# A change to a kernel

A Trainium2 kernel in raw Bass for eight cores. Each change is traced through the code before it is run; then its result is given, and at the end why.

## The inputs

From the reference program:

~~~python
D_MODEL = 1024
BATCH = 4
SEQ = 4096
DEPTH = 1
CHUNK = 64
N_META = 16
Q_BLOCK = 128
D_CONV = 512
CONV_WIDTH = 31
N_HEADS = 8
QK_NOPE = 64
QK_ROPE = 32
V_HEAD = 64
D_ATTN = N_HEADS * V_HEAD
Q_LORA = 384
KV_LORA = 256
ROPE_THETA = 10000.0
D_MIX = D_CONV + D_ATTN
D_IN = 2 * D_CONV + Q_LORA + KV_LORA + QK_ROPE
D_FF = 2816
FFN_CONV_WIDTH = 3
EPS = 1e-6
NEG = -1e30
def setup_inputs(seed: int = 0) -> dict:
    key = jax.random.key(seed)
    ks = jax.random.split(key, 24)
    f32 = jnp.float32
    def nrm(k, shape, scale):
        return jax.random.normal(k, shape, f32) * scale
    def gain(k, shape):
        return 1.0 + 0.02 * jax.random.normal(k, shape, f32)
    L = DEPTH
    return {
        'x': jax.random.normal(ks[0], (BATCH, SEQ, D_MODEL), f32),
        'meta_tokens': nrm(ks[1], (N_META, D_MODEL), 1.0),
        'mix_norm_g': gain(ks[2], (L, D_MODEL)),
        'w_in': nrm(ks[3], (L, D_MODEL, D_IN), D_MODEL ** -0.5),
        'q_norm_g': gain(ks[4], (L, Q_LORA)),
        'w_uq': nrm(ks[5], (L, Q_LORA, N_HEADS * (QK_NOPE + QK_ROPE)), Q_LORA ** -0.5),
        'kv_norm_g': gain(ks[6], (L, KV_LORA)),
        'w_ukv': nrm(ks[7], (L, KV_LORA, N_HEADS * (QK_NOPE + V_HEAD)), KV_LORA ** -0.5),
        'conv_w': nrm(ks[8], (L, CONV_WIDTH, D_CONV), CONV_WIDTH ** -0.5),
        'conv_b': nrm(ks[9], (L, D_CONV), 0.02),
        'conv_ln_g': gain(ks[10], (L, D_CONV)),
        'conv_ln_b': nrm(ks[11], (L, D_CONV), 0.02),
        'conv_out_g': gain(ks[12], (L, D_CONV)),
        'attn_out_g': gain(ks[13], (L, D_ATTN)),
        'w_out': nrm(ks[14], (L, D_MIX, D_MODEL), D_MIX ** -0.5),
        'ffn_norm_g': gain(ks[15], (L, D_MODEL)),
        'w_ffn_up': nrm(ks[16], (L, D_MODEL, 2 * D_FF), D_MODEL ** -0.5),
        'ffn_conv_w': nrm(ks[17], (L, FFN_CONV_WIDTH, 2 * D_FF), FFN_CONV_WIDTH ** -0.5),
        'ffn_conv_b': nrm(ks[18], (L, 2 * D_FF), 0.02),
        'w_ffn_down': nrm(ks[19], (L, D_FF, D_MODEL), D_FF ** -0.5),
        'final_norm_g': gain(ks[20], (D_MODEL,)),
    }
~~~

## The kernel

This version passes the check below. Parts that the changes do not touch are left out, as marked.

~~~python
import numpy as np
import ml_dtypes
from contextlib import ExitStack
import concourse.bass as bass
import concourse.mybir as mybir
from concourse.bass_utils import run_bass_kernel_spmd
F32 = mybir.dt.float32
BF = mybir.dt.bfloat16
AF = mybir.ActivationFunctionType
ALU = mybir.AluOpType
D = 1024
SEG = 512
SEGW = SEG + 2
NQ = 4 * SEGW
HALO = 32
NOWN = 2048
NPRE = 2048
NMETA = 16
NK = NPRE + NMETA + NOWN
KOWN = NPRE + NMETA
EPS = 1e-6
SCALE = 96 ** -0.5
NEGM = -30000.0
V_GOUT = 0
V_CB = 8
V_LG = V_CB + 16
V_LB = V_LG + 16
V_FW = V_LB + 16
V_FB = V_FW + 132
NV = V_FB + 44
class Arena:
    def __init__(self, nc, lo=16512, hi=229344):
        self.nc = nc
        self.lo = lo
        self.hi = hi
        self.n = 0
    def _size(self, shape, dt):
        n = 1
        for x in shape[1:]:
            n *= x
        b = n * (2 if dt == BF else 4)
        return (b + 31) // 32 * 32
    def up(self, name, shape, dt=F32):
        sz = self._size(shape, dt)
        off = self.lo
        self.lo += sz
        assert self.lo <= self.hi, ("SBUF overflow", name, self.lo, self.hi)
        self.n += 1
        return self.nc.alloc_sbuf_tensor_at("%s_%d" % (name, self.n), list(shape), dt, offset=off)
    def down(self, name, shape, dt=F32):
        sz = self._size(shape, dt)
        self.hi -= sz
        assert self.lo <= self.hi, ("SBUF overflow", name, self.lo, self.hi)
        self.n += 1
        return self.nc.alloc_sbuf_tensor_at("%s_%d" % (name, self.n), list(shape), dt, offset=self.hi)
def blocks_of(n, bs=128):
    return [(r, min(bs, n - r)) for r in range(0, n, bs)]
def build():
    nc = bass.Bass("TRN2", target_bir_lowering=False)
    es = ExitStack()
    def dram(name, shape, dt=F32, out=False):
        return nc.dram_tensor(name, list(shape), dt, kind="ExternalOutput" if out else "ExternalInput")
# ... lines 63 to 70 left out
    maskq_d = dram("maskq", [17, NQ], BF)
    ident_d = dram("ident", [128, 128], BF)
    cpat_d = dram("cpat", [128, 164], BF)
    wtab_d = dram("wtab", [128, 16, 36])
# ... lines 75 to 88 left out
    h1_d = nc.dram_tensor("h1_spill", [NOWN, D], F32, kind="Internal")
    A = Arena(nc)
    ident = A.up("ident", [128, 128], BF)
    cpat = A.up("cpat", [128, 164], BF)
    identf = A.up("identf", [128, 128])
# ... lines 94 to 97 left out
    stat1 = A.up("stat1", [128, 34 * 3])
    statu = A.up("statu", [128, 50 * 3])
    statc = A.up("statc", [128, 3, 34])
    statf = A.up("statf", [128, 18 * 3])
# ... lines 102 to 109 left out
    ps = es.enter_context(nc.psum_tensor("ps", [128, 8, 512], F32))
    psb = ps.bitcast(BF)
    mark_persist = A.lo
    ckvnT = A.up("ckvnT", [128, 2, NK], BF)
    mark_krot = A.lo
    krotT = A.up("krotT", [32, NK], BF)
    A.lo = mark_krot
    ropeq = A.up("ropeq", [128, 4, SEGW])
# ... lines 118 to 124 left out
    R = A.up("R", [128, 16, 4, 136], BF)
    def rg(g):
        return g % 4 * 4 + g // 4
    mark_R = A.lo
    T = A.up("T", [128, 16, 36, 32], BF)
# ... lines 130 to 141 left out
    junk = A.up("junk", [128, D], BF)
    junku = A.up("junku", [128, 384], BF)
    nbs = [A.up("nb%d" % i, [128, D], BF) for i in range(2)]
    nTs = [A.up("nT%d" % i, [128, 8, 512], BF) for i in range(3)]
    latkv = [A.up("latkv%d" % i, [128, 256], BF) for i in range(2)]
    latq = [A.up("latq%d" % i, [128, 384], BF) for i in range(2)]
    krot_sb = [A.up("krotsb%d" % i, [128, 32], BF) for i in range(2)]
    rtmp = A.up("rtmp", [128, 4, 16])
    sig_sb = [A.up("sig%d" % i, [128, 512]) for i in range(2)]
# ... lines 151 to 155 left out
    NX = len(xts)
# ... lines 157 to 212 left out
    def sem(name):
        return es.enter_context(nc.semaphore(name))
    def other_block(n):
        return (xp_d, n * 128, 128, "other", n, n * 128, None, n, None)
    def own_block(n):
        return (xw_d, n * 128, 128, "own", n, KOWN + n * 128, n * 128, 17 + n, 1 + n)
# ... lines 219 to 236 left out
    def units_of(b):
        return [n for n in (kv_at.get(b), q_at.get(b)) if n is not None]
    at_block = {(blk[3], blk[4]): b for b, blk in enumerate(B1)}
    NT_SLOT = [0, 1, 2, 1]
    GL = []
# ... lines 242 to 248 left out
    GLU_OF_SEG = [4, 8, 12, 20]
    GLU_OF_HALO = 16
    NWGLU = [4, 6, 7, 9, 10, 12, 13, 15]
    def nT_of(b):
        _, _, nb, kind, n = B1[b][:5]
        if kind == "own":
            return nTs[NT_SLOT[n // 4]][:, :, n % 4 * 128:n % 4 * 128 + nb]
        if kind == "halo":
            return nTs[0][:, :, 0:nb]
        return nTp[n % 2][:, :, 0:nb]
    def nT_readers(b):
        _, _, _, kind, n = B1[b][:5]
        if kind == "other" and n >= 2:
            return units_of(at_block["other", n - 2])[-1] + 1, 0
        if kind == "halo":
            return units_of(at_block["own", 3])[-1] + 1, 4
        if (kind, n) == ("own", 12):
            return units_of(at_block["own", 7])[-1] + 1, 8
        return 0, 0
    def on_dve(b):
        return b < 14 and b % 2 == 1
    def n_dve(b):
        return sum(on_dve(x) for x in range(b))
    def n_act(b):
        return b - n_dve(b)
# ... lines 274 to 298 left out
    s_plat = sem("lat_product")
    s_usq = sem("lat_squared")
    s_ume = sem("lat_mean_eps")
    s_urc = sem("lat_rstd")
    s_rope = sem("krot_parts")
    s_lat = sem("lat_normed")
    s_pltr = sem("lat_transposed")
    s_latT = sem("latT_copied")
    s_pglu = sem("glu_product")
    s_sig = sem("glu_sigmoid")
    s_glu = sem("glu_done")
    END1 = [(s_nT, n_act(NB1)), (s_nTb, n_dve(NB1)), (s_latT, NU1), (s_lat, NU1), (s_glu, 20), (s_pltr, NU1), (s_pglu, 20), (s_nb, NB1)]
    CU = [(s, v) for s in range(3) for v in range(4)] + [(3, -1)] + [(3, v) for v in range(4)]
    STAT_AFTER = {5: 0, 9: 1, 12: 2}
    TURN_AFTER = {7: 0, 11: 1, 14: 2}
    s_ysp = sem("conv_squared_pool")
    def on_pool(x):
        return CU[x][1] in (1, 3)
    def squares(x, pool):
        return sum(on_pool(y) == pool for y in range(x + 1))
    def slot_free(s, v):
        return (4 * s + v - 6) // 4 + 1
# ... lines 321 to 342 left out
    def last_conv_unit(s):
        return max(x for x, cu in enumerate(CU) if cu[0] == s)
    def tok_cols(tile, halo, kc, k, r):
        return halo[:, kc, :] if k < 0 else tile[:, kc, k * SEG + r:k * SEG + r + 128]
# ... lines 347 to 354 left out
    def key_unit(pr, c0, eng):
        return ("K", pr, c0, NMETA if c0 == NPRE else SEG, eng)
    def value_unit(pr, i):
        return ("V", pr, v_sets[i], NMETA if i == 4 else 128, "dve")
    def query_unit(h, k):
        return ("Q", h, k, 8 if k < 0 else SEG, "dve")
# ... lines 361 to 384 left out
    def evictions(un):
        return 1 if un[0] in ("V", "S", "N") or (un[0] == "Q" and un[2] < 0) else 2 if un[0] == "K" else 3
# ... lines 387 to 399 left out
    def slot_units(h, k):
        return [x for x in attention_units(h) if x[2] == k]
    def slot_supply(pr, h, k, eng):
        return [key_unit(pr, k * SEG, eng), query_unit(h, k), key_unit(pr, KOWN + k * SEG, eng), value_unit(pr, k), value_unit(pr, 5 + k)]
# ... lines 404 to 457 left out
    NG, NE = len(gidx), len(eidx)
    bank7_before = {u: bank7[i - 1] for i, u in enumerate(bank7) if i >= 1}
    def needed(un):
        _, h, k, grp, first, last = un
        tiles = {(m[0] // SEG * SEG if m[0] < NPRE else NPRE if m[0] == NPRE else KOWN + (m[0] - KOWN) // SEG * SEG) for m in grp}
        us = [supply_of[("K", h // 2, c0)] for c0 in tiles] + [supply_of[("Q", h, k)]]
        return (max([act_at[x] for x in us if x in act_at], default=0), max([kv_at3[x] for x in us if x in kv_at3], default=0),
                max(q_at3[x] for x in us if x in q_at3))
    def needed_values(un):
        return max(kv_at3[supply_of[("V", un[1] // 2, m[2] if un[0] == "H" else m[3])]] for m in un[3])
# ... lines 468 to 482 left out
    NSP = [5, 6, 5]
    NPROD = len(nprod_at)
    DOWN_BANK = [4, 0, 2, 6]
    def up_bank(m):
        return 2 * ((m + 1) % 3)
    UPU = [(j, k) for j in range(22) for k in range(4)]
# ... lines 489 to 524 left out
    def sp_phases(e, s, n0, count):
        if n0 == 0:
            e.wait_ge(s_glu, GLU_OF_SEG[s])
        for n in range(n0, n0 + count):
            f, gm = n // 4, n % 4
            e.dma_start(R[f * 32:f * 32 + 32, 4 * gm:4 * gm + 4, s, 8:136], uT[gm * 32:gm * 32 + 32, :, s, f, :]).then_inc(s_rel[s], 16)
    def sp_program(e):
        e.dma_start(xts[0][:], xp_d.ap()[0:128, :]).then_inc(s_x[0], 16)
        e.dma_start(gin[:], gin_d.ap()).then_inc(s_gin, 16)
        e.dma_start(ident[:], ident_d.ap()).then_inc(s_ident, 16)
        for b, (src, row, nb, kind, n, kcol, wcol, ck, cq) in enumerate(B1):
            if b >= NX:
                e.wait_ge(s_nb, b - NX + 1)
            if b >= 1:
                e.dma_start(xts[b % NX][:nb], src.ap()[row:row + nb, :]).then_inc(s_x[b % NX], 16)
            if b == 2:
                e.dma_start(gkv[:], gkv_d.ap()).then_inc(s_gains, 16)
# ... lines 542 to 562 left out
        for i in range(4):
            e.dma_start(KTs[i][64:96, :], krotT[:, :]).then_inc(s_msk, 16)
            for (r0, r1) in ((0, 16), (16, 17)):
                e.dma_start(KTs[i][96 + r0:96 + r1, :], maskk_d.ap()[r0:r1, :]).then_inc(s_msk, 16)
# ... lines 567 to 627 left out
    def pool_root(e, s):
        e.wait_ge(s_var, s + 1 if s < 3 else 5)
        if s == 3:
            e.tensor_tensor(lnh[:, 8:12], lnh[:, 4:8], mhalf[0:4, 0:1].broadcast_to([4, 4]), ALU.pow).then_inc(s_lrh, 1)
            e.wait_ge(s_lrh, 1)
        e.tensor_tensor(lns[:, 8:12], lns[:, 4:8], mhalf[:, 0:1].broadcast_to([128, 4]), ALU.pow).then_inc(s_lrs, 1)
        e.wait_ge(s_lrs, s + 1)
    def pool_program(e):
# ... lines 636 to 639 left out
        for t in range(STEPS1):
            b = t - 6
            if 0 <= b < NB1:
                nb = B1[b][2]
                for n in units_of(b):
                    e.wait_ge(s_usq, n + 1)
                    e.tensor_scalar(statu[:nb, 3 * n + 1:3 * n + 2], statu[:nb, 3 * n:3 * n + 1], EPS, None, ALU.add).then_inc(s_ume, 1)
                    e.wait_ge(s_ume, n + 1)
                    e.tensor_tensor(statu[:nb, 3 * n + 2:3 * n + 3], statu[:nb, 3 * n + 1:3 * n + 2], mhalf[:nb, 0:1], ALU.pow).then_inc(s_urc, 1)
            b = t - 1
            if 0 <= b < NB1:
# ... lines 651 to 686 left out
        for u in sorted(list(q_at3) + [s_at[s] - 10.5 for s in s_at] + [s_at[3] + 2.5, min(gidx) + 0.25]):
# ... lines 688 to 711 left out
            QT = QTs[h % 4]
# ... lines 713 to 733 left out
            e.wait_ge(s, v)
        for t in range(NF1 + 4):
            n = t
            if n < NF1:
                nb = F1B[n][2]
                e.wait_ge(s_oms, n + 1)
                e.tensor_tensor(statc[:nb, 2, 17 + n:18 + n], statc[:nb, 1, 17 + n:18 + n], mhalf[:nb, 0:1], ALU.pow).then_inc(s_orstd, 1)
            n = t - 3
            if 0 <= n < NF1:
                nb = F1B[n][2]
                e.wait_ge(s_hms, n + 1)
                e.tensor_tensor(statf[:nb, 3 * n + 2:3 * n + 3], statf[:nb, 3 * n + 1:3 * n + 2], mhalf[:nb, 0:1], ALU.pow).then_inc(s_hrc, 1)
        for m in range(88):
            j, k = UPU[m]
            if k == 0:
                if j == 0:
                    e.wait_ge(s_pmix, 2 * NF1)
                    for i in range(3):
                        e.wait_ge(s_spill[i], 64 * NSP[i])
                    e.wait_ge(s_pn2, NF1)
                    e.wait_ge(s_hsq, NF1)
                e.dma_start(wdn[:, j, :], wdn_d.ap()[:, j, :], max_dma_last_dim=8192).then_inc(s_wdn, 16)
            e.wait_ge(s_sg, m + 1)
            e.wait_ge(s_tap, 4 * m + 4)
            e.tensor_tensor(actT[:, j, k, 0:SEG - 2], sgs[m % 2][:, 0:SEG - 2], accs[m % 3][1][:, 2:SEG], ALU.mult).then_inc(s_act, 1)
            if k == 3 and j + 4 < 22:
                e.wait_ge(s_pux, j + 1)
                e.dma_start(wups[j % 4][:], wup_d.ap()[j + 4], max_dma_last_dim=8192).then_inc(s_wup[j % 4], 16)
        for n in range(16):
            e.wait_ge(s_dms, n + 1)
            e.tensor_tensor(statd[:, 3 * n + 2:3 * n + 3], statd[:, 3 * n + 1:3 * n + 2], mhalf[:, 0:1], ALU.pow).then_inc(s_drc, 1)
    def pe_stage1(e):
        e.wait_ge(s_ident, 16)
        glu_at = {gl[5]: m for m, gl in enumerate(GL)}
        for t in range(STEPS1):
            b = t - 7
            if 0 <= b < NB1:
                nb = B1[b][2]
                for n in units_of(b):
                    _, kind, k = U1[n]
                    tb = 2 + n % 2
                    e.wait_ge(s_lat, n + 1)
                    if n >= 2:
                        e.wait_ge(s_latT, n - 1)
                    if kind == "kv":
                        e.transpose(psb[:, tb, 0:nb], latkv[k % 2][:nb, 0:128], ident[:nb, :nb])
                        e.transpose(psb[:, tb, 128:128 + nb], latkv[k % 2][:nb, 128:256], ident[:nb, :nb])
                        e.transpose(psb[0:32, tb, 256:256 + nb], krot_sb[k % 2][:nb, 0:32], ident[:nb, :nb]).then_inc(s_pltr, 1)
                    else:
                        e.transpose(psb[:, tb, 0:nb], latq[k % 2][:nb, 0:128], ident[:nb, :nb])
                        e.transpose(psb[:, tb, 128:128 + nb], latq[k % 2][:nb, 128:256], ident[:nb, :nb])
                        e.transpose(psb[:, tb, 256:256 + nb], latq[k % 2][:nb, 256:384], ident[:nb, :nb]).then_inc(s_pltr, 1)
            if t in glu_at:
                m = glu_at[t]
                nT, last, i, k, ntok, _ = GL[m]
                e.wait_ge(s_nT, n_act(last + 1))
                e.wait_ge(s_nTb, n_dve(last + 1))
                if m == 0:
                    e.wait_ge(s_wglu, 128)
                if m >= 1:
                    e.wait_ge(s_glu, m)
                for kc in range(8):
                    e.matmul(ps[:, 6, 0:ntok], win[:, kc, i * 128:(i + 1) * 128], nT[:, kc, 0:ntok], start=(kc == 0), stop=(kc == 7))
                for kc in range(8):
                    mm = e.matmul(ps[:, 7, 0:ntok], win[:, kc, 512 + i * 128:512 + (i + 1) * 128], nT[:, kc, 0:ntok], start=(kc == 0), stop=(kc == 7))
                mm.then_inc(s_pglu, 1)
                if m >= 17:
                    pe_conv_unit(e, m - 17)
            b = t - 5
            if 0 <= b < NB1:
                nb, nT = B1[b][2], nT_of(b)
                if b == 0:
                    e.wait_ge(s_wkv, 16)
                if on_dve(b):
                    e.wait_ge(s_nTb, n_dve(b + 1))
                else:
                    e.wait_ge(s_nT, n_act(b + 1))
                for n in units_of(b):
                    _, kind, k = U1[n]
                    bank = 4 + n % 2
                    if n >= 2:
                        e.wait_ge(s_lat, n - 1)
                    if kind == "q" and k == 0:
                        e.wait_ge(s_wq, 16)
                    lo, w = (1408, 288) if kind == "kv" else (1024, 384)
                    for kc in range(8):
                        mm = e.matmul(ps[:nb, bank, 0:w], nT[:, kc, :], win[:, kc, lo:lo + w], start=(kc == 0), stop=(kc == 7))
                    mm.then_inc(s_plat, 1)
            b = t - 3
            if 0 <= b < NB1:
                nb = B1[b][2]
                e.wait_ge(s_nb, b + 1)
                if b >= 2:
                    if on_dve(b - 2):
                        e.wait_ge(s_nTb, n_dve(b - 1))
                    else:
                        e.wait_ge(s_nT, n_act(b - 1))
                for kc in range(8):
                    mm = e.transpose(psb[:, b % 2, kc * 128:kc * 128 + nb], nbs[b % 2][:nb, kc * 128:(kc + 1) * 128], ident[:nb, :nb])
                mm.then_inc(s_ptr, 1)
    def pe_conv_unit(e, x):
        s, v = CU[x]
        if x == 0:
            e.wait_ge(s_nT, n_act(NB1))
            e.wait_ge(s_nTb, n_dve(NB1))
            e.wait_ge(s_relh, 16 * 16)
        if x == 2:
            e.wait_ge(s_latT, NU1)
        if x == 4:
            e.wait_ge(s_lat, NU1)
        if v == 0:
            e.wait_ge(s_rel[s], 16 * 16)
        if s == 0:
            e.wait_ge(s_T, 4 * v + 4)
        if x >= 5:
            e.wait_ge(s_y, x - 4)
        if v < 0:
            for g in range(16):
                for m in range(1, 9):
                    mm = e.matmul(ps[:, x % 5, g * 4:g * 4 + 4], T[:, g, 4 * m:4 * m + 4, :].rearrange("p a b -> p (a b)"), R[:, rg(g), :, m - 1],
                                  start=(g == 0 and m == 1), stop=(m == 8), skip_group_check=True)
        else:
            for gi in range(4):
                g = 4 * v + gi
                for m in range(9):
                    mm = e.matmul(ps[:, x % 5, gi * 128:gi * 128 + 128], T[:, g, 4 * m:4 * m + 4, :].rearrange("p a b -> p (a b)"), R[:, rg(g), s, m:m + 128],
                                  start=(gi == 0 and m == 0), stop=(m == 8), skip_group_check=True)
        mm.then_inc(s_pcv, 1)
    def pe_stats(e, s):
        x = last_conv_unit(s)
        e.wait_ge(s_ybf, x + 1)
        e.wait_ge(s_ysq, squares(x, False))
        e.wait_ge(s_ysp, squares(x, True))
        if s >= 1:
            e.wait_ge(s_wm, s)
            e.wait_ge(s_var, s)
        for (c0, full, halo) in ((0, ybf, ybh), (4, ysq, ysh)):
            for g in range(16):
                mm = e.matmul(ps[:, 6, c0:c0 + 4], full[:, (4 * s + g // 4) % 6, g % 4, :], phase_mean, start=(c0 == 0 and g == 0), stop=(g == 15), skip_group_check=True)
            if s == 3:
                for g in range(16):
                    mm = e.matmul(ps[0:4, 6, 8 + c0:12 + c0], halo[:, g, :], phase_mean, start=False, stop=(g == 15), skip_group_check=True)
        mm.then_inc(s_pstat, 1)
    def pe_turn(e, s):
        e.wait_ge(s_wm, s + 1 if s < 3 else 5)
        e.wait_ge(s_wr, s + 1)
        e.wait_ge(s_idf, 1)
        for z in range(2):
            mm = e.transpose(ps[:, 7, 132 * z:132 * z + 128], wide[:, z, :], identf[:])
            if s == 3:
                mm = e.transpose(ps[:, 7, 132 * z + 128:132 * z + 132], wideh[:, z, :], identf[0:4, 0:4])
        return mm
# ... lines 886 to 899 left out
    def pe_attention(e):
# ... lines 901 to 903 left out
        for t in range(len(U3) + 4):
            u = t
            if u in nprod_at:
                un = U3[u]
                if u in slot:
                    r = slot[u]
                    bank = 2 * (r % 3)
                    if r >= 3:
                        v = slot_user[r - 3]
# ... lines 913 to 916 left out
                else:
                    bank = 7
                    if u not in bank7_before:
                        e.wait_ge(s_mr, 3)
# ... lines 921 to 926 left out
                if un[0] == "K":
                    _, pr, c0, n, eng = un
                    for kc in range(2):
                        mm = e.matmul(ps[:, bank, 0:n], wk[:, kc, pr * 128:(pr + 1) * 128], ckvnT[:, kc, c0:c0 + n], start=(kc == 0), stop=(kc == 1))
                    mm.then_inc(s_prod, 1)
                elif un[0] == "V":
                    _, pr, vs, nk, eng = un
                    for i, bi in enumerate(vs):
                        for kc in range(2):
                            mm = e.matmul(ps[:nk, bank, i * 128:(i + 1) * 128], ckvnT[:, kc, v_cols[bi]:v_cols[bi] + nk], wv[:, kc, pr * 128:(pr + 1) * 128],
                                          start=(i == 0 and kc == 0), stop=(kc == 1), skip_group_check=True)
                    mm.then_inc(s_prod, 1)
# ... lines 939 to 949 left out
                else:
                    _, h, k, n, eng = un
                    for kc in range(3):
                        qin = cqnH[:, kc, :] if k < 0 else cqnT[:, kc, k * SEG:(k + 1) * SEG]
                        mm = e.matmul(ps[:, bank, 0:n], wuq[:, kc, h, :], qin, start=(kc == 0), stop=(kc == 2))
                    mm.then_inc(s_prod, 1)
            elif u in gidx:
# ... lines 957 to 968 left out
                KT, QT = KTs[h % 4], QTs[h % 4]
# ... lines 970 to 1019 left out
    def pe_mix(e):
# ... lines 1021 to 1023 left out
        for t in range(NF1 + 4):
            n = t
            if n < NF1:
# ... lines 1027 to 1029 left out
                for i in range(4):
                    src = ohal[:, i * 128:(i + 1) * 128] if n == 0 else otok[:, n - 1, i * 128:(i + 1) * 128]
                    mm = e.transpose(psb[:, 7, i * 128:i * 128 + nb], src, ident[:nb, :nb])
                mm.then_inc(s_potr, 1)
            n = t - 2
# ... lines 1035 to 1048 left out
            if 0 <= n < NF1:
# ... lines 1050 to 1053 left out
                for kc in range(8):
                    mm = e.transpose(psb[:, 6, kc * 128:kc * 128 + nb], n2s[n % 2][:nb, kc * 128:(kc + 1) * 128], ident[:nb, :nb])
                mm.then_inc(s_pn2, 1)
            if t >= NF1 + 1:
                pe_up_unit(e, t - NF1 - 1)
    def pe_up(e):
        for m in range(3, 88):
            pe_up_unit(e, m)
# ... lines 1062 to 1074 left out
                    mm = e.matmul(ps[:, b0 + z, :], wups[j % 4][:, kc, z * 128:(z + 1) * 128], nT2[:, kc, k, 0:SEG], start=(kc == 0), stop=(kc == 7))
            mm.then_inc(s_pup, 1)
            if k == 3:
                for z in range(2):
                    for kc in range(8):
                        mm = e.matmul(ps[:, 6 + z, j * 16:(j + 1) * 16], wups[j % 4][:, kc, z * 128:(z + 1) * 128], nT2[:, kc, :, SEG - 2:SEG + 2],
                                      start=(j == 0 and kc == 0), stop=(kc == 7), skip_group_check=True)
                mm.then_inc(s_pux, 1)
    def pe_down(e):
        e.wait_ge(s_wdn, 16 * 22)
        for n in range(16):
            b0 = DOWN_BANK[n % 4]
            if n % 4 == 0:
                e.wait_ge(s_act, 85 + n // 4)
            if n == 3:
                e.wait_ge(s_ext, 13)
            if n < 3:
                e.wait_ge(s_tap, 4 * (86 + n))
            if n >= 4:
                e.wait_ge(s_dadd, 2 * (n - 3))
            k, r = n // 4, (n % 4) * 128
            for half in range(2):
                for j in range(22):
                    mm = e.matmul(ps[:, b0 + half, :], actT[:, j, k, r:r + 128], wdn[:, j, half * 512:(half + 1) * 512], start=(j == 0), stop=(j == 21))
                if n == 15 or half == 1:
                    mm.then_inc(s_pdn, 1)
    def pe_program(e):
        pe_stage1(e)
        pe_stage2(e)
        pe_attention(e)
        pe_mix(e)
        pe_up(e)
        pe_down(e)
    def act_stage1(e):
        glu_at = {gl[5] + 1: m for m, gl in enumerate(GL)}
        for t in range(STEPS1):
            b = t - 8
            if 0 <= b < NB1:
                nb, kcol, wcol = B1[b][2], B1[b][5], B1[b][6]
                for n in units_of(b):
                    tb = 2 + n % 2
                    e.wait_ge(s_pltr, n + 1)
                    if U1[n][1] == "kv":
                        src = psb[:, tb, 0:256].rearrange("p (k t) -> p k t", k=2)[:, :, 0:nb]
                        e.activation(ckvnT[:, :, kcol:kcol + nb], src, AF.Copy)
                        e.activation(krotT[0:32, kcol:kcol + nb], psb[0:32, tb, 256:256 + nb], AF.Copy).then_inc(s_latT, 1)
                    else:
                        if wcol == -1:
                            src = psb[:, tb, 0:384].rearrange("p (k f s n) -> p k s f n", k=3, f=4, s=4)[:, :, :, 2:4, 7]
                            e.activation(cqnH[:].rearrange("p k (s t) -> p k s t", s=4), src, AF.Copy).then_inc(s_latT, 1)
                        else:
                            src = psb[:, tb, 0:384].rearrange("p (k t) -> p k t", k=3)
                            e.activation(cqnT[:, :, wcol:wcol + nb], src, AF.Copy).then_inc(s_latT, 1)
            if t in glu_at:
                m = glu_at[t]
                ntok = GL[m][4]
                e.wait_ge(s_pglu, m + 1)
                if m >= 2:
                    e.wait_ge(s_glu, m - 1)
                e.activation(sig_sb[m % 2][:, 0:ntok], ps[:, 7, 0:ntok], AF.Sigmoid).then_inc(s_sig, 1)
            b = t - 6
            if 0 <= b < NB1:
                nb = B1[b][2]
                for n in units_of(b):
                    w = 256 if U1[n][1] == "kv" else 384
                    e.wait_ge(s_plat, n + 1)
                    if n >= 1:
                        e.wait_ge(s_usq, n)
                    e.activation(junku[:nb, 0:w], ps[:nb, 4 + n % 2, 0:w], AF.Square, scale=w ** -0.5, accum_out=statu[:nb, 3 * n + 0:3 * n + 1]).then_inc(s_usq, 1)
            b = t - 4
            if 0 <= b < NB1 and not on_dve(b):
                nb = B1[b][2]
                e.wait_ge(s_ptr, b + 1)
                lat_done, glu_done = nT_readers(b)
                if lat_done:
                    e.wait_ge(s_plat, lat_done)
                if glu_done:
                    e.wait_ge(s_pglu, glu_done)
                src = psb[:, b % 2, :].rearrange("p (k t) -> p k t", k=8)[:, :, 0:nb]
                e.activation(nT_of(b), src, AF.Copy).then_inc(s_nT, 1)
            b = t - 1
            if 0 <= b < NB1:
                nb = B1[b][2]
                e.wait_ge(s_x[b % NX], 16 * (b // NX + 1))
                if b >= 1:
                    e.wait_ge(s_xsq, b)
                e.activation(junk[:nb], xts[b % NX][:nb], AF.Square, scale=D ** -0.5, accum_out=stat1[:nb, 3 * b + 0:3 * b + 1]).then_inc(s_xsq, 1)
    def act_square_unit(e, x):
        s, v = CU[x]
        if v >= 0 and 4 * s + v >= 6:
            e.wait_ge(s_pstat, slot_free(s, v))
        e.wait_ge(s_y, x + 1)
        if v < 0:
            e.activation(ysh[:], ys[s][:, :, 128:132], AF.Square).then_inc(s_ysq, 1)
        else:
            e.activation(ysq[:, (4 * s + v) % 6, :, :], ys[s][:, 4 * v:4 * v + 4, 0:128], AF.Square).then_inc(s_ysq, 1)
    def act_swish(e, s):
        for g in range(16):
            if g % 8 == 0:
                e.wait_ge(s_t2, 2 * s + g // 8 + 1)
            e.activation(R[:, rg(g), s, 8:136], ys[s][:, g, 0:128], AF.Silu, bias=vecs[:, V_LB + g:V_LB + g + 1],
                         scale=vecs[:, V_LG + g:V_LG + g + 1]).then_inc(s_sw, 1)
        if s == 3:
            e.wait_ge(s_hz, 2)
            e.activation(swHp[:], ys[s][:, :, 128:132], AF.Silu).then_inc(s_swh, 1)
    def act_stage2(e):
        for (s, v) in END1:
            e.wait_ge(s, v)
        e.wait_ge(s_vecs, 16)
# ... lines 1184 to 1194 left out
    def act_attention(e):
        for u, un in enumerate(U3):
# ... lines 1197 to 1200 left out
            if u in act_at:
                _, pr, c0, n, eng = un
                e.wait_ge(s_prod, nprod_at[u])
                for i in range(2):
                    ev = e.activation(KTs[2 * pr % 4 + i][0:64, c0:c0 + n], ps[64 * i:64 * i + 64, 2 * (slot[u] % 3), 0:n], AF.Copy)
                ev.then_inc(s_pact, 1)
                continue
# ... lines 1208 to 1213 left out
            if kind == "H":
                if h >= 1:
                    e.wait_ge(s_pv, pv_halo[h - 1])
                e.activation(PTh[:].rearrange("p b c -> p (b c)")[:, 0:232], ps[:, b0, 0:232], AF.Exp, scale=SCALE).then_inc(s_exp, 1)
            else:
                w = grp[-1][5] + SEG - grp[-1][4]
                nk = max(m[1] for m in grp)
                if g >= 3:
                    e.wait_ge(s_pv, g - 2)
                e.activation(PTs[g % 3][:nk, 0:w], ps[:nk, b0:b0 + 2, :].rearrange("p b c -> p (b c)")[:, 0:w], AF.Exp, scale=SCALE).then_inc(s_exp, 1)
    def act_mix(e):
        for (s, v) in END3:
            e.wait_ge(s, v)
        for t in range(NF1 + 4):
            n = t
            if n < NF1:
                nb = F1B[n][2]
                src = ohal[:, :] if n == 0 else otok[:, n - 1, :]
                if n >= 1:
                    e.wait_ge(s_osq, n)
                e.activation(junko[:nb], src, AF.Square, scale=512 ** -0.5, accum_out=statc[:nb, 0, 17 + n:18 + n]).then_inc(s_osq, 1)
                e.wait_ge(s_osq, n + 1)
                e.activation(statc[:nb, 1, 17 + n:18 + n], statc[:nb, 0, 17 + n:18 + n], AF.Identity, bias=EPS).then_inc(s_oms, 1)
            n = t - 4
            if 0 <= n < NF1:
                nb = F1B[n][2]
                e.wait_ge(s_pn2, n + 1)
                src = psb[:, 6, :].rearrange("p (k t) -> p k t", k=8)
                k, r, nb = F1B[n]
                if n == 0:
                    for hh in range(2):
                        n8 = src[:, 4 * hh:4 * hh + 4, 0:8].rearrange("p h (k c) -> p h k c", c=2)
                        if hh == 0:
                            e.activation(nT2[:, 0:4, :, 0:2], n8, AF.Copy)
                        else:
                            e.activation(nT2[:, 4:8, :, 0:2], n8, AF.Copy).then_inc(s_nT2, 1)
                else:
                    for hh in range(2):
                        ev = e.activation(nT2[:, 4 * hh:4 * hh + 4, k, 2 + r:2 + r + 128].rearrange("c k (n f) -> c k f n", f=4),
                                          src[:, 4 * hh:4 * hh + 4, 0:128].rearrange("c k (f n) -> c k f n", f=4), AF.Copy)
                    ev.then_inc(s_nT2, 1)
            n = t - 2
            if 0 <= n < NF1:
                nb = F1B[n][2]
                e.wait_ge(s_h, 4 * n + 4)
                e.activation(junk5[:nb], h1s[n % 3][:nb], AF.Square, accum_out=statf[:nb, 3 * n:3 * n + 1]).then_inc(s_hsq, 1)
                e.wait_ge(s_hsq, n + 1)
                e.activation(statf[:nb, 3 * n + 1:3 * n + 2], statf[:nb, 3 * n:3 * n + 1], AF.Identity, bias=EPS, scale=1.0 / D).then_inc(s_hms, 1)
    def act_up(e):
        e.wait_ge(s_pmix, 2 * NF1)
        for t in range(88 + 3):
            m = t - 1
            if 0 <= m < 88:
# ... lines 1267 to 1270 left out
                for z in range(2):
                    cc = j + 22 * z
                    e.activation(accs[m % 3][z][:], ps[:, up_bank(m) + z, :], AF.Identity,
                                 bias=vecs[:, V_FB + cc:V_FB + cc + 1], scale=vecs[:, V_FW + cc * 3 + 2:V_FW + cc * 3 + 3]).then_inc(s_acc, 1)
            m = t - 2
            if 0 <= m < 88:
# ... lines 1277 to 1282 left out
    def act_down(e):
        for n in range(15):
            e.wait_ge(s_dadd, 2 * n + 2)
            e.activation(junk6[:], h1r[n % 3][:], AF.Square, accum_out=statd[:, 3 * n:3 * n + 1]).then_inc(s_dsq, 1)
            e.wait_ge(s_dsq, n + 1)
            e.activation(statd[:, 3 * n + 1:3 * n + 2], statd[:, 3 * n:3 * n + 1], AF.Identity, bias=EPS, scale=1.0 / D).then_inc(s_dms, 1)
        e.wait_ge(s_dadd, 31)
        e.activation(junk6[:, 0:512], h1r[0][:, 0:512], AF.Square, accum_out=statd[:, 48:49]).then_inc(s_dsq, 1)
        e.wait_ge(s_dsq, 16)
        e.activation(statd[:, 49:50], statd[:, 48:49], AF.Identity, bias=EPS, scale=1.0 / D).then_inc(s_dhalf, 1)
        e.wait_ge(s_dadd, 32)
        e.activation(junk6[:, 512:1024], h1r[0][:, 512:1024], AF.Square, accum_out=statd[:, 45:46]).then_inc(s_dsq, 1)
        e.wait_ge(s_dsq, 17)
        e.wait_ge(s_dhalf, 1)
        e.activation(statd[:, 46:47], statd[:, 45:46], AF.Identity, bias=statd[:, 49:50], scale=1.0 / D).then_inc(s_dms, 1)
    def act_program(e):
        act_stage1(e)
        act_stage2(e)
        act_attention(e)
        act_mix(e)
        act_up(e)
        act_down(e)
    def dve_stage1(e):
        e.wait_ge(s_ident, 16)
        e.tensor_copy(identf[:], ident[:]).then_inc(s_idf, 1)
        glu_at = {gl[5] + 1: m for m, gl in enumerate(GL)}
        for t in range(STEPS1):
            if t in glu_at:
                m = glu_at[t]
                _, _, i, k, ntok, _ = GL[m]
                e.wait_ge(s_sig, m + 1)
                if k < 0:
                    e.tensor_tensor(uTh[:, :, i, :, :].rearrange("c f s n -> c f (s n)"), ps[:, 6, 0:128].rearrange("c (f x) -> c f x", f=4),
                                    sig_sb[m % 2][:, 0:128].rearrange("c (f x) -> c f x", f=4), ALU.mult).then_inc(s_glu, 1)
                else:
                    e.tensor_tensor(uT[:, i, k, :, :].rearrange("c f (r n) -> c r f n", r=4),
                                    ps[:, 6, 0:512].rearrange("c (r f n) -> c r f n", r=4, f=4),
                                    sig_sb[m % 2][:, 0:512].rearrange("c (r f n) -> c r f n", r=4, f=4), ALU.mult).then_inc(s_glu, 1)
            b = t - 6
            if 0 <= b < NB1:
                nb, ck, cq = B1[b][2], B1[b][7], B1[b][8]
                for n in units_of(b):
                    _, kind, k = U1[n]
                    bank = 4 + n % 2
                    if n == 0:
                        e.wait_ge(s_gains, 16 * 2)
                    e.wait_ge(s_urc, n + 1)
                    if kind == "kv":
                        if k >= 2:
                            e.wait_ge(s_pltr, kv_order[k - 2] + 1)
                        x1 = ps[:nb, bank, 256:272]
                        x2 = ps[:nb, bank, 272:288]
                        cos = csk[:nb, ck, 0:16]
                        sin = csk[:nb, ck, 16:32]
                        kr = krot_sb[k % 2]
                        e.tensor_tensor(rtmp[:nb, 0, :], x1, cos, ALU.mult).then_inc(s_rope, 1)
                        e.tensor_tensor(rtmp[:nb, 1, :], x2, sin, ALU.mult).then_inc(s_rope, 1)
                        e.wait_ge(s_rope, 6 * k + 2)
                        e.tensor_tensor(kr[:nb, 0:16], rtmp[:nb, 0, :], rtmp[:nb, 1, :], ALU.subtract).then_inc(s_rope, 1)
                        e.tensor_tensor(rtmp[:nb, 2, :], x2, cos, ALU.mult).then_inc(s_rope, 1)
                        e.tensor_tensor(rtmp[:nb, 3, :], x1, sin, ALU.mult).then_inc(s_rope, 1)
                        e.wait_ge(s_rope, 6 * k + 5)
                        e.tensor_tensor(kr[:nb, 16:32], rtmp[:nb, 2, :], rtmp[:nb, 3, :], ALU.add).then_inc(s_rope, 1)
                        e.scalar_tensor_tensor(latkv[k % 2][:nb, 0:256], ps[:nb, bank, 0:256], statu[:nb, 3 * n + 2:3 * n + 3], gkv[:nb], ALU.mult, ALU.mult).then_inc(s_lat, 1)
                    else:
                        if k == 0:
                            e.wait_ge(s_gq, 16)
                        if k >= 2:
                            e.wait_ge(s_pltr, q_order[k - 2] + 1)
                        e.scalar_tensor_tensor(latq[k % 2][:nb, 0:384], ps[:nb, bank, 0:384], statu[:nb, 3 * n + 2:3 * n + 3], gq[:nb], ALU.mult, ALU.mult).then_inc(s_lat, 1)
            b = t - 4
            if 0 <= b < NB1 and on_dve(b):
                nb = B1[b][2]
                e.wait_ge(s_ptr, b + 1)
                src = psb[:, b % 2, :].rearrange("p (k t) -> p k t", k=8)[:, :, 0:nb]
                e.tensor_copy(nT_of(b), src).then_inc(s_nTb, 1)
            b = t - 2
            if 0 <= b < NB1:
                nb = B1[b][2]
                if b == 0:
                    e.wait_ge(s_gin, 16)
                e.wait_ge(s_xrc, b + 1)
                if b >= 2:
                    e.wait_ge(s_ptr, b - 1)
                e.scalar_tensor_tensor(nbs[b % 2][:nb], xts[b % NX][:nb], stat1[:nb, 3 * b + 2:3 * b + 3], gin[:nb], ALU.mult, ALU.mult).then_inc(s_nb, 1)
            if t == 19:
                e.wait_ge(s_wtab, 16)
                e.wait_ge(s_cpat, 16)
            if t == 36:
                e.wait_ge(s_plat, units_of(at_block["other", 16])[-1] + 1)
            if 19 <= t < 33 or t in (36, 37):
                g = t - 19 if t < 33 else t - 22
                e.tensor_tensor(T[:, g, :, :], chan_eye.unsqueeze(1).broadcast_to([128, 36, 32]),
                                wtab[:, g, :].unsqueeze(2).broadcast_to([128, 36, 32]), ALU.mult).then_inc(s_T, 1)
    def dve_variance(e, s):
        e.wait_ge(s_pstat, s + 1)
        if s >= 1:
            e.wait_ge(s_pex, s)
            e.wait_ge(s_lrs, s)
        if s == 3:
            e.tensor_copy(wideh[:, 0, :].rearrange("p (f c) -> p f c", c=32), ps[0:4, 6, 8:12].unsqueeze(2).broadcast_to([4, 4, 32])).then_inc(s_wm, 1)
            e.wait_ge(s_wm, 4)
            e.tensor_tensor(lnh[:, 0:4], ps[0:4, 6, 8:12], wideh[:, 0, 0:128:32], ALU.mult).then_inc(s_v1, 1)
            e.wait_ge(s_v1, 4)
            e.scalar_tensor_tensor(lnh[:, 4:8], ps[0:4, 6, 12:16], EPS, lnh[:, 0:4], ALU.add, ALU.subtract).then_inc(s_var, 1)
        e.tensor_copy(wide[:, 0, :].rearrange("p (f c) -> p f c", c=32), ps[:, 6, 0:4].unsqueeze(2).broadcast_to([128, 4, 32])).then_inc(s_wm, 1)
        e.wait_ge(s_wm, s + 1 if s < 3 else 5)
        e.tensor_tensor(lns[:, 0:4], ps[:, 6, 0:4], wide[:, 0, 0:128:32], ALU.mult).then_inc(s_v1, 1)
        e.wait_ge(s_v1, s + 1 if s < 3 else 5)
        e.scalar_tensor_tensor(lns[:, 4:8], ps[:, 6, 4:8], EPS, lns[:, 0:4], ALU.add, ALU.subtract).then_inc(s_var, 1)
    def dve_widen(e, s):
        e.wait_ge(s_lrs, s + 1)
        if s == 3:
            e.wait_ge(s_lrh, 1)
            e.tensor_copy(wideh[:, 1, :].rearrange("p (f c) -> p f c", c=32), lnh[:, 8:12].unsqueeze(2).broadcast_to([4, 4, 32]))
        e.tensor_copy(wide[:, 1, :].rearrange("p (f c) -> p f c", c=32), lns[:, 8:12].unsqueeze(2).broadcast_to([128, 4, 32])).then_inc(s_wr, 1)
    def dve_turned(e, s):
        w = 132 if s == 3 else 128
        if s >= 1:
            e.wait_ge(s_t1, 2 * s)
            e.wait_ge(s_t2, 2 * s)
        return e.tensor_copy(mr[:, :, 0:w], ps[:, 7, 0:264].rearrange("p (z n) -> p z n", z=2)[:, :, 0:w])
    def dve_centre(e, s):
        w = 132 if s == 3 else 128
        if s < 3:
            e.wait_ge(s_mr, s + 1)
        e.wait_ge(s_ysq, squares(last_conv_unit(s), False))
        e.wait_ge(s_ysp, squares(last_conv_unit(s), True))
        e.wait_ge(s_ybf, last_conv_unit(s) + 1)
        for hf in range(2):
            y = ys[s][:, 8 * hf:8 * hf + 8, 0:w]
            e.tensor_tensor(y, y, mr[:, 0, 0:w].unsqueeze(1).broadcast_to([128, 8, w]), ALU.subtract).then_inc(s_t1, 1)
    def dve_scale(e, s, hf):
        w = 132 if s == 3 else 128
        if hf == 0:
            e.wait_ge(s_t1, 2 * s + 2)
        y = ys[s][:, 8 * hf:8 * hf + 8, 0:w]
        e.tensor_tensor(y, y, mr[:, 1, 0:w].unsqueeze(1).broadcast_to([128, 8, w]), ALU.mult).then_inc(s_t2, 1)
    def dve_halo_gain(e):
        yh = ys[3][:, :, 128:132]
        e.wait_ge(s_t2, 8)
        e.tensor_tensor(yh, yh, vecs[:, V_LG:V_LG + 16].unsqueeze(2).broadcast_to([128, 16, 4]), ALU.mult).then_inc(s_hz, 1)
        e.wait_ge(s_hz, 1)
        e.tensor_tensor(yh, yh, vecs[:, V_LB:V_LB + 16].unsqueeze(2).broadcast_to([128, 16, 4]), ALU.add).then_inc(s_hz, 1)
# ... lines 1427 to 1454 left out
    def dve_attention(e):
# ... lines 1456 to 1459 left out
        for t in range(len(U3) + 5):
# ... lines 1461 to 1472 left out
            if u in eidx:
                _, h, k = U3[u]
                n = eidx[u]
                bank = 6
                if n == 0:
                    e.wait_ge(s_pstat, 4)
# ... lines 1479 to 1483 left out
                if k < 0:
                    e.reciprocal(rd[0:8, 0:1], ps[0:8, bank, 64:65]).then_inc(s_orc, 1)
                    e.wait_ge(s_orc, n + 1)
                    e.tensor_scalar(ohal[:, h * 64:(h + 1) * 64], ps[0:8, bank, 0:64], rd[0:8, 0:1], None, ALU.mult).then_inc(s_omul, 1)
                else:
                    pv = ps[:, bank, 0:260].rearrange("p (q d) -> p q d", q=4)
                    e.reciprocal(rd[:, :], pv[:, :, 64]).then_inc(s_orc, 1)
                    e.wait_ge(s_orc, n + 1)
                    e.tensor_tensor(otok[:, 4 * k:4 * k + 4, h * 64:(h + 1) * 64], pv[:, :, 0:64], rd[:, :].unsqueeze(2).broadcast_to([128, 4, 64]), ALU.mult).then_inc(s_omul, 1)
            u = t - 1
            if u in kv_at3 or u in q_at3:
# ... lines 1495 to 1518 left out
                else:
# ... lines 1520 to 1522 left out
                    QT = QTs[h % 4]
# ... lines 1524 to 1535 left out
    def dve_mix(e):
# ... lines 1537 to 1540 left out
        for t in range(NF1 + 4):
            n = t
            if n < NF1:
                nb = F1B[n][2]
                e.wait_ge(s_potr, n + 1)
                if n >= 3:
                    e.wait_ge(s_pmix, 2 * (n - 2))
                e.tensor_copy(oTs[n % 3][:, :, 0:nb], psb[:, 7, 0:512].rearrange("p (i t) -> p i t", i=4)[:, :, 0:nb]).then_inc(s_oT, 1)
            n = t - 2
            if 0 <= n < NF1:
# ... lines 1551 to 1570 left out
    def dve_up(e):
        for t in range(88 + 3):
            m = t - 1
            if 0 <= m < 88:
                j, k = UPU[m]
                for z in range(2):
                    cc = j + 22 * z
                    ac = accs[m % 3][z][:, 2:SEG]
                    bank = up_bank(m) + z
                    e.wait_ge(s_acc, 2 * m + z + 1)
                    e.scalar_tensor_tensor(ac, ps[:, bank, 1:SEG - 1], vecs[:, V_FW + cc * 3 + 1:V_FW + cc * 3 + 2], ac, ALU.mult, ALU.add).then_inc(s_tap, 1)
                    e.wait_ge(s_tap, 4 * m + 2 * z + 1)
                    e.scalar_tensor_tensor(ac, ps[:, bank, 0:SEG - 2], vecs[:, V_FW + cc * 3:V_FW + cc * 3 + 1], ac, ALU.mult, ALU.add).then_inc(s_tap, 1)
        e.wait_ge(s_pux, 22)
        for z in range(2):
# ... lines 1586 to 1623 left out
    def dve_program(e):
        dve_stage1(e)
        dve_stage2(e)
        dve_attention(e)
        dve_mix(e)
        dve_up(e)
        dve_down(e)
# ... lines 1631 to 1638 left out
def _rows(v, n):
    return np.ascontiguousarray(np.asarray(v, np.float32).reshape(n, 128).T)
ORDER = np.arange(512).reshape(4, 32, 4).transpose(0, 2, 1).reshape(512)
HORDER = np.arange(32).reshape(8, 4).T
def _prep_shared(inp):
    f = lambda a: np.asarray(a, np.float32)
    sh = {}
    sh["meta"] = np.ascontiguousarray(f(inp["meta_tokens"]))
    sh["ident"] = np.eye(128, dtype=np.float32).astype(ml_dtypes.bfloat16)
    vecs = np.zeros((128, NV), np.float32)
    gout = np.concatenate([f(inp["conv_out_g"])[0], f(inp["attn_out_g"])[0]])
    vecs[:, V_GOUT:V_GOUT + 8] = _rows(gout, 8)
    phased = lambda v: np.tile(np.asarray(v, np.float32).reshape(16, 32).T, (4, 1))
# ... lines 1652 to 1664 left out
    cpat[:, 0:32] = np.tile(np.eye(32), (4, 1))
# ... lines 1666 to 1692 left out
    lk = np.tile(ORDER, 4) // 64
# ... lines 1694 to 1700 left out
def _cs_table(pos, nblk_rows):
    inv = 1.0 / (10000.0 ** (np.arange(0, 32, 2, dtype=np.float32) / np.float32(32)))
    inv = inv.astype(np.float32)
    out = np.zeros((128, len(pos), 32), np.float32)
    for b, p in enumerate(pos):
        ang = (np.asarray(p, np.float32)[:, None] * inv[None, :]).astype(np.float32)
        out[:len(p), b, 0:16] = np.cos(ang)
        out[:len(p), b, 16:32] = np.sin(ang)
    return out
# ... lines 1710 to 1743 left out
def core_slice(exp, c):
    b, p = c // 2, c % 2
    return np.concatenate([exp[b, (2 * k + p) * 512:(2 * k + p + 1) * 512] for k in range(4)], axis=0)
_NC_CACHE = {}
# ... lines 1748 to 1766 left out
~~~

## The check

Each version is built for the chip and then run in the instruction-level simulator with its race detector on. The run must end, and the outputs must be finite and agree with the reference within bounds. A version can fail by a data race, a semaphore race, a deadlock, NaN or inf, wrong values, a read of memory that it has not written, or a refusal by the build. The simulator fills memory that was never written with NaN and refuses most reads of bytes that still belong to an earlier tile.

## Change 1, to the kernel above

~~~diff
--- before.py
+++ after.py
@@ -771,18 +771,18 @@
                 nb = B1[b][2]
                 for n in units_of(b):
                     _, kind, k = U1[n]
-                    tb = 2 + n % 2
+                    tb = 512 * (n % 2)
                     e.wait_ge(s_lat, n + 1)
                     if n >= 2:
                         e.wait_ge(s_latT, n - 1)
                     if kind == "kv":
-                        e.transpose(psb[:, tb, 0:nb], latkv[k % 2][:nb, 0:128], ident[:nb, :nb])
-                        e.transpose(psb[:, tb, 128:128 + nb], latkv[k % 2][:nb, 128:256], ident[:nb, :nb])
-                        e.transpose(psb[0:32, tb, 256:256 + nb], krot_sb[k % 2][:nb, 0:32], ident[:nb, :nb]).then_inc(s_pltr, 1)
+                        e.transpose(psb[:, 2, tb:tb + nb], latkv[k % 2][:nb, 0:128], ident[:nb, :nb])
+                        e.transpose(psb[:, 2, tb + 128:tb + 128 + nb], latkv[k % 2][:nb, 128:256], ident[:nb, :nb])
+                        e.transpose(psb[0:32, 2, tb + 256:tb + 256 + nb], krot_sb[k % 2][:nb, 0:32], ident[:nb, :nb]).then_inc(s_pltr, 1)
                     else:
-                        e.transpose(psb[:, tb, 0:nb], latq[k % 2][:nb, 0:128], ident[:nb, :nb])
-                        e.transpose(psb[:, tb, 128:128 + nb], latq[k % 2][:nb, 128:256], ident[:nb, :nb])
-                        e.transpose(psb[:, tb, 256:256 + nb], latq[k % 2][:nb, 256:384], ident[:nb, :nb]).then_inc(s_pltr, 1)
+                        e.transpose(psb[:, 2, tb:tb + nb], latq[k % 2][:nb, 0:128], ident[:nb, :nb])
+                        e.transpose(psb[:, 2, tb + 128:tb + 128 + nb], latq[k % 2][:nb, 128:256], ident[:nb, :nb])
+                        e.transpose(psb[:, 2, tb + 256:tb + 256 + nb], latq[k % 2][:nb, 256:384], ident[:nb, :nb]).then_inc(s_pltr, 1)
             if t in glu_at:
                 m = glu_at[t]
                 nT, last, i, k, ntok, _ = GL[m]
@@ -810,9 +810,9 @@
                     e.wait_ge(s_nT, n_act(b + 1))
                 for n in units_of(b):
                     _, kind, k = U1[n]
-                    bank = 4 + n % 2
-                    if n >= 2:
-                        e.wait_ge(s_lat, n - 1)
+                    bank = 3 + n % 3
+                    if n >= 3:
+                        e.wait_ge(s_lat, n - 2)
                     if kind == "q" and k == 0:
                         e.wait_ge(s_wq, 16)
                     lo, w = (1408, 288) if kind == "kv" else (1024, 384)
@@ -839,7 +839,7 @@
             e.wait_ge(s_relh, 16 * 16)
         if x == 2:
             e.wait_ge(s_latT, NU1)
-        if x == 4:
+        if x == 3:
             e.wait_ge(s_lat, NU1)
         if v == 0:
             e.wait_ge(s_rel[s], 16 * 16)
@@ -1112,18 +1112,18 @@
             if 0 <= b < NB1:
                 nb, kcol, wcol = B1[b][2], B1[b][5], B1[b][6]
                 for n in units_of(b):
-                    tb = 2 + n % 2
+                    tb = 512 * (n % 2)
                     e.wait_ge(s_pltr, n + 1)
                     if U1[n][1] == "kv":
-                        src = psb[:, tb, 0:256].rearrange("p (k t) -> p k t", k=2)[:, :, 0:nb]
+                        src = psb[:, 2, tb:tb + 256].rearrange("p (k t) -> p k t", k=2)[:, :, 0:nb]
                         e.activation(ckvnT[:, :, kcol:kcol + nb], src, AF.Copy)
-                        e.activation(krotT[0:32, kcol:kcol + nb], psb[0:32, tb, 256:256 + nb], AF.Copy).then_inc(s_latT, 1)
+                        e.activation(krotT[0:32, kcol:kcol + nb], psb[0:32, 2, tb + 256:tb + 256 + nb], AF.Copy).then_inc(s_latT, 1)
                     else:
                         if wcol == -1:
-                            src = psb[:, tb, 0:384].rearrange("p (k f s n) -> p k s f n", k=3, f=4, s=4)[:, :, :, 2:4, 7]
+                            src = psb[:, 2, tb:tb + 384].rearrange("p (k f s n) -> p k s f n", k=3, f=4, s=4)[:, :, :, 2:4, 7]
                             e.activation(cqnH[:].rearrange("p k (s t) -> p k s t", s=4), src, AF.Copy).then_inc(s_latT, 1)
                         else:
-                            src = psb[:, tb, 0:384].rearrange("p (k t) -> p k t", k=3)
+                            src = psb[:, 2, tb:tb + 384].rearrange("p (k t) -> p k t", k=3)
                             e.activation(cqnT[:, :, wcol:wcol + nb], src, AF.Copy).then_inc(s_latT, 1)
             if t in glu_at:
                 m = glu_at[t]
@@ -1140,7 +1140,7 @@
                     e.wait_ge(s_plat, n + 1)
                     if n >= 1:
                         e.wait_ge(s_usq, n)
-                    e.activation(junku[:nb, 0:w], ps[:nb, 4 + n % 2, 0:w], AF.Square, scale=w ** -0.5, accum_out=statu[:nb, 3 * n + 0:3 * n + 1]).then_inc(s_usq, 1)
+                    e.activation(junku[:nb, 0:w], ps[:nb, 3 + n % 3, 0:w], AF.Square, scale=w ** -0.5, accum_out=statu[:nb, 3 * n + 0:3 * n + 1]).then_inc(s_usq, 1)
             b = t - 4
             if 0 <= b < NB1 and not on_dve(b):
                 nb = B1[b][2]
@@ -1323,10 +1323,10 @@
                 nb, ck, cq = B1[b][2], B1[b][7], B1[b][8]
                 for n in units_of(b):
                     _, kind, k = U1[n]
-                    bank = 4 + n % 2
+                    bank = 3 + n % 3
                     if n == 0:
                         e.wait_ge(s_gains, 16 * 2)
-                    e.wait_ge(s_urc, n + 1)
+                    e.wait_ge(s_usq, n + 1)
                     if kind == "kv":
                         if k >= 2:
                             e.wait_ge(s_pltr, kv_order[k - 2] + 1)
@@ -1343,12 +1343,14 @@
                         e.tensor_tensor(rtmp[:nb, 3, :], x1, sin, ALU.mult).then_inc(s_rope, 1)
                         e.wait_ge(s_rope, 6 * k + 5)
                         e.tensor_tensor(kr[:nb, 16:32], rtmp[:nb, 2, :], rtmp[:nb, 3, :], ALU.add).then_inc(s_rope, 1)
+                        e.wait_ge(s_urc, n + 1)
                         e.scalar_tensor_tensor(latkv[k % 2][:nb, 0:256], ps[:nb, bank, 0:256], statu[:nb, 3 * n + 2:3 * n + 3], gkv[:nb], ALU.mult, ALU.mult).then_inc(s_lat, 1)
                     else:
                         if k == 0:
                             e.wait_ge(s_gq, 16)
                         if k >= 2:
                             e.wait_ge(s_pltr, q_order[k - 2] + 1)
+                        e.wait_ge(s_urc, n + 1)
                         e.scalar_tensor_tensor(latq[k % 2][:nb, 0:384], ps[:nb, bank, 0:384], statu[:nb, 3 * n + 2:3 * n + 3], gq[:nb], ALU.mult, ALU.mult).then_inc(s_lat, 1)
             b = t - 4
             if 0 <= b < NB1 and on_dve(b):
~~~

### Trace

1. The hunks in order.
 - `pe_stage1` transposes: `tb` becomes `512 * (n % 2)`, a column offset. All units now write bank 2 of `psb`, even units in the lower half and odd units in the upper half. The waits on `s_lat` and `s_latT` stay.
 - `pe_stage1` products: `bank = 3 + n % 3`, banks 3, 4, 5. The reuse wait is `s_lat >= n - 2` from n = 3.
 - `pe_conv_unit`: the `s_lat >= NU1` wait moves from x == 4 to x == 3.
 - `act_stage1` copies: the sources become bank 2 at offset `tb`.
 - `act_stage1` Square: reads bank `3 + n % 3`.
 - `dve_stage1`: same bank formula, the first wait is `s_usq`, and `s_urc` is waited for just before each `scalar_tensor_tensor`.

2. Bounds of the new transpose columns. `psb` is `ps` of [128, 8, 512] F32 viewed as BF, so a bank holds 1024 columns. An odd unit uses 512 to 512 + 384 = 896 at most, and the key rotation of a kv unit ends at 512 + 256 + 128 = 896. The byte offset of column 512 is 1024, a 4-byte boundary. The byte ranges of even and odd units are disjoint and in bounds.

3. Does one transpose disturb the other half through the written bits? The Trainium skill's PSUM page says a transpose of 2-byte elements never accumulates and overwrites, and that clearing touches bits, not data. Nothing accumulates in bank 2 during these units, so the data of the other half stays. No fault in the bits.

4. Can PE write bank 2 while ACT reads it? The lines on PE, for unit n: `e.wait_ge(s_lat, n + 1)`, then for n >= 2 `e.wait_ge(s_latT, n - 1)`, then three transposes, the last with `.then_inc(s_pltr, 1)`. On ACT, for unit n: `e.wait_ge(s_pltr, n + 1)`, then the copies out, the last with `.then_inc(s_latT, 1)`.
 - n = 0: PE waits for `s_lat >= 1`, writes columns 0 to 383 at most, and raises `s_pltr` to 1. ACT may then read bank 2.
 - n = 1: PE waits only for `s_lat >= 2`. There is no `s_latT` wait, since n < 2. It writes bank 2 from column 512.
 - n = 2: `s_latT >= 1`, so unit 0 has been copied; unit 1 may still be being copied.
 - A middle unit, n = 20: `s_latT >= 19`, meaning units 0 to 18 are copied. Unit 19 is not covered.
 - The last, n = NU1 - 1: `s_latT >= NU1 - 2`, so unit NU1 - 2 is not covered.
 The wait protects the half being rewritten, two units back, but not the bank against the reader of unit n - 1. Before the change those two units lay in banks 2 and 3.

5. Does some other chain order ACT's copy of unit n - 1 before PE's transposes of unit n? Take consecutive blocks b - 1 and b with one unit each. PE transposes block b at its step t = b + 7, and ACT copies block b - 1 at its step t = b + 7.
 - `s_lat` for block b comes from DVE step b + 6, after `s_urc`, after `s_usq` from ACT's Square at ACT step b + 6. That precedes ACT step b + 7, so it orders only the copy of block b - 2.
 - Earlier PE waits, at PE step b + 6: the product of block b + 1 needs its nT copy (ACT or DVE step b + 5) and an older `s_lat`. The transposes of block b + 3 need `s_nb >= b + 4` (DVE step b + 5) and the nT copy of block b + 1 (step b + 5). The GLU waits need `s_glu >= m`, an earlier product whose sigmoid ran no later than ACT step b + 6.
 None reaches ACT step b + 7, so this direction has no edge.

6. Does a chain order the transposes of unit n before the copy of unit n - 1 instead? ACT waits `s_pltr >= n`, which unit n - 1 alone meets. ACT's preceding waits at step b + 6 include `s_plat` for block b (PE step b + 5), `s_ptr` for block b + 2 (PE step b + 5), `s_pglu` of a GLU issued by PE step b + 5, and `s_x`; the others there (`s_pltr` for block b - 2, `s_glu`, `s_usq`, `s_xsq`) reach no later PE step. None covers PE step b + 7. The two accesses are unordered.

7. The same with two units in one block, as `units_of` allows. PE issues unit n + 1 directly after unit n, its `s_lat` coming from the same DVE step. ACT starts copying unit n when `s_pltr` reaches n + 1, exactly as PE goes on to unit n + 1 in the same bank. The overlap is then likely, not merely possible.

8. Do disjoint columns excuse it? The PSUM page says two engines on one bank and quadrant collide whether or not they touch the same bytes, and that the hardware does not arbitrate. The transposes write partitions 0 to 127 and the copies read 0 to 127, so every quadrant is shared. The question ends in a fault.

9. Product banks. Unit 3 reuses bank 3 after `s_lat >= 1`, so unit 0 is normalised; unit 4 waits for 2, bank 4; the general unit n waits until unit n - 3 is done. `s_lat` of that unit follows its `s_urc` and hence ACT's Square. Bank 3 no longer takes transposes. These reuses are ordered.

10. DVE's earlier read. It waits `s_usq >= n + 1`, so ACT's Square on that bank is finished before DVE reads columns 256 to 287. `s_urc >= n + 1` stands before both reads of `statu` column 3n + 2. `rtmp` and `krot_sb` keep their `s_rope` and `s_pltr` waits. Pool's work on `statu` touches other bytes than the rope operations. This closes.

11. Conv units. Units x = 0 and 1 use banks 0 and 1. Unit x = 2 writes bank 2 after `s_latT >= NU1`. Unit x = 3 writes bank 3 after `s_lat >= NU1`, and units 4 and 5 follow in order on PE. The moved wait suits banks 3 to 5. With `s_lat` advancing independently of conv unit 3, no new cycle shows; `pe_stage2` is left out, but the wait was already needed one unit later.

12. Weighing. The widened product ring and the moved waits hold. The packed transposes do not: PE writing unit n and ACT reading unit n - 1 share bank 2 with no edge either way, from units 0 and 1 onward. Data would land right in bytes, so the failure expected first is the race detector's PSUM bank conflict in stage 1, ahead of any value comparison.

Verdict before the run: it fails with a data race (chance of passing: 6 in 100).

### Result

The version failed with a data race.

~~~text
PsumBankConflict: PSUM bank conflict (core 0): PE WRITE(ps) and the earlier Activation READ(ps) both use PSUM bank 2, partitions 0-31, and nothing orders them: the earlier instruction is Activation instruction #13 and engine PE is only synchronized with Activation instructions through #10.
Prior Instruction I-12698 : ACT Activation out=[dt.bfloat16@krotT_17_59_set:[[4112, 32], [1, 128]]] in=[dt.bfloat16@ps_set+2304:[[8192, 32], [1, 128]], 0, 1, 0] func=ActivationFunctionType.Copy  update:S[latT_copied]++1
Current Instruction I-2076 :  PE Matmult out=[dt.bfloat16@ps_set+2560:[[8192, 128], [1, 128]]] in=[dt.bfloat16@ident_1_43_set:[[128, 128], [1, 128]], dt.bfloat16@latkv1_45_87_set:[[256, 128], [1, 128]]] start_tensor_calc=True stop_tensor_calc=True is_transpose=True tile_size=(128, 128) tile_position=(0, 0) 
~~~

## Trying a fix

Steps 4 to 8 found it: ACT #13 reads `ps_set+2304`, unit 0's key rotation; PE writes `ps_set+2560`, unit 1's first transpose, both in bank 2. PE is synchronized with ACT only through #10. A repair must make each unit's transposes follow the preceding unit's copy.

~~~diff
--- before.py
+++ after.py
@@ -774,6 +774,6 @@
                     tb = 512 * (n % 2)
                     e.wait_ge(s_lat, n + 1)
-                    if n >= 2:
-                        e.wait_ge(s_latT, n - 1)
+                    if n >= 1:
+                        e.wait_ge(s_latT, n)
                     if kind == "kv":
                         e.transpose(psb[:, 2, tb:tb + nb], latkv[k % 2][:nb, 0:128], ident[:nb, :nb])
~~~

From unit 1 on, `s_latT >= n` puts unit n - 1's last read of bank 2 before unit n's first write. The risk is a cycle: the second unit of block b now needs ACT step b + 8 to begin. ACT's printed waits through step b + 7 need PE only through step b + 6, so none shows, although the input ring's depth is left out. Packed halves and the three product banks stay, and conv reuse remains covered. Chance of passing: 92 in 100.

The patched version passed the check.

The run bears out that `s_latT >= n` puts each unit's transposes after the preceding unit's copy, while `s_pltr >= n + 1` still puts each copy after its own transposes. It also shows that no deadlock follows, which the forecast had left to the unseen ring depth; the version was not run on a chip. The patch cures the fault. It gives up overlap between PE's transposes of a unit and ACT's copy of the preceding one. "A repair must make each unit's transposes follow" is too strong: neighbours in separate banks, as before the change, need no such order.

## Why change 1 failed

The rule comes from the Trainium skill's PSUM page: two engines on one bank and quadrant need an order even at disjoint columns. Before the change `tb = 2 + n % 2` chose the bank, so the wait for unit n - 2 covered the last copy out of it. A chip could be harmed where the accesses overlap in time: the page gives a collision error and mostly wrong data for a colliding read. Not run on a chip.

The trace in hindsight. The forecast was right. Steps 4 to 6 decided it: `s_latT >= n - 1` leaves unit n - 1 uncovered, and no other chain reaches its copy.

Step 8 is false in "the copies read 0 to 127, so every quadrant is shared": the `krotT` copy, the one reported, reads `psb[0:32, ...]`, partitions 0 to 31. Its "The transposes write partitions 0 to 127" fails likewise for the key transpose, which writes `psb[0:32, ...]`. That one quadrant is enough.

Step 5's GLU part and step 11's cycle check rest partly on left-out lines (`GL`, `pe_stage2`). Step 11's "banks 3 to 5" fits the products only: a conv unit uses bank `x % 5`, so unit 5 takes bank 0. The patched version keeps the product ring of step 9, the early read of step 10 and the moved conv wait of step 11, and it passed, so the check found no fault in them.

To carry over. When a change packs two PSUM buffers of a ring into halves of one bank, check that a wait or a chain of waits orders the writer of one half against the other half's reader on another engine wherever the two share a 32-partition quadrant, since the PSUM page asks for order by bank and quadrant, not by column.
